# A change to a kernel

A Trainium2 kernel in Tile. Each change is traced through the code before it is run; then its result is given, and at the end why.

## The inputs

From the reference program:

~~~python
D_MODEL = 1024
BATCH = 1
SEQ = 512
DEPTH = 1
GRID_W = 64
EPS = 1e-6
D_CONV = 1024
CONV_WIDTH = 3
N_HEADS = 8
N_KV_HEADS = 2
HEAD_DIM = 128
AXIS_DIM = HEAD_DIM // 2
ROPE_THETA = 10000.0
Q_BLOCK = 128
D_Q = N_HEADS * HEAD_DIM
D_KV = N_KV_HEADS * HEAD_DIM
N_GROUPS = 8
EXPERTS_PER_GROUP = 8
N_EXPERTS = N_GROUPS * EXPERTS_PER_GROUP
TOP_K = 2
D_EXPERT = 512
MOE_BLOCK = 128
IN_SPLITS = (D_CONV, D_CONV, D_CONV, D_Q, D_KV, D_KV, D_MODEL, D_MODEL)
D_IN = D_CONV * 3 + D_Q + 2 * D_KV + 2 * D_MODEL
kernel_name = "hybrid_conv_attn_hiermoe_block"
_drawn_inputs = setup_inputs
def setup_inputs(seed: int = 0) -> dict:
    key = jax.random.key(seed)
    ks = jax.random.split(key, 16)
    def nrm(k, shape, scale):
        return jax.random.normal(k, shape, jnp.float32) * scale
    return {
        "x": nrm(ks[0], (BATCH, SEQ, D_MODEL), 1.0),
        "norm1_g": 1.0 + nrm(ks[1], (DEPTH, D_MODEL), 0.02),
        "w_in": nrm(ks[2], (DEPTH, D_MODEL, D_IN), D_MODEL ** -0.5),
        "conv_w": nrm(ks[3], (DEPTH, CONV_WIDTH, D_CONV), CONV_WIDTH ** -0.5),
        "q_norm_g": 1.0 + nrm(ks[4], (DEPTH, HEAD_DIM), 0.02),
        "k_norm_g": 1.0 + nrm(ks[5], (DEPTH, HEAD_DIM), 0.02),
        "w_conv_out": nrm(ks[6], (DEPTH, D_CONV, D_MODEL), D_CONV ** -0.5),
        "w_attn_out": nrm(ks[7], (DEPTH, D_Q, D_MODEL), D_Q ** -0.5),
        "w_o": nrm(ks[8], (DEPTH, D_MODEL, D_MODEL), D_MODEL ** -0.5),
        "norm2_g": 1.0 + nrm(ks[9], (DEPTH, D_MODEL), 0.02),
        "w_group": nrm(ks[10], (DEPTH, D_MODEL, N_GROUPS), D_MODEL ** -0.5),
        "w_router": nrm(ks[11], (DEPTH, D_MODEL, N_EXPERTS), D_MODEL ** -0.5),
        "w1": nrm(ks[12], (DEPTH, N_EXPERTS, D_MODEL, D_EXPERT), D_MODEL ** -0.5),
        "w3": nrm(ks[13], (DEPTH, N_EXPERTS, D_MODEL, D_EXPERT), D_MODEL ** -0.5),
        "w2": nrm(ks[14], (DEPTH, N_EXPERTS, D_EXPERT, D_MODEL), D_EXPERT ** -0.5),
    }
def setup_inputs(seed=0):
    import zlib
    import numpy as np
    out = dict(_drawn_inputs(seed))
    spreads = {}
    factors = {'q_norm_g': 8.0, 'k_norm_g': 8.0, 'norm2_g': 2.994}
    for name, (base, spread) in spreads.items():
        noise = np.random.default_rng([zlib.crc32(name.encode()), seed]).standard_normal(out[name].shape)
        drawn = base * np.exp(spread * noise) if base else spread * noise
        out[name] = __import__('jax').numpy.asarray(drawn.astype(out[name].dtype))
    for name, factor in factors.items():
        out[name] = (out[name] * factor).astype(out[name].dtype)
    return out
~~~

## The kernel

This version passes the check below.

~~~python
from contextlib import ExitStack
import numpy as np
import concourse.bass as bass
import concourse.tile as tile
from concourse import mybir
from concourse.masks import make_identity
from concourse._compat import with_exitstack
F32 = mybir.dt.float32
F32R = mybir.dt.float32r
BF16 = mybir.dt.bfloat16
I32 = mybir.dt.int32
AF = mybir.ActivationFunctionType
OP = mybir.AluOpType
AX = mybir.AxisListType.X
PSUM = bass.MemoryType.PSUM
P = 128
T = 512
NT = T // P
D = 1024
NK = D // P
HD = 128
NH = 8
NKV = 2
EPS = 1e-6
NE = 64
NG = 8
FE = 512
CAP = 32
LOADS = (0, 1, 2, 4, 5)
CUTS = (0, 256, 512, 768, 1024)
OVB = 128
C_CB, C_CC, C_CX, C_Q, C_K, C_V, C_GC, C_GA = 0, 1024, 2048, 3072, 4096, 4352, 4608, 5632
@with_exitstack
def block_kernel(ctx, tc, x, norm1_g, w_in, conv_w, q_norm_g, k_norm_g, w_conv_out,
                 w_attn_out, w_o, norm2_g, w_group, w_router, w1, w3, w2, rope, out):
    nc = tc.nc
    V, A, G, TE = nc.vector, nc.scalar, nc.gpsimd, nc.tensor
    x = x[0]
    out = out[0]
    w_in, w_conv_out, w_attn_out, w_o = w_in[0], w_conv_out[0], w_attn_out[0], w_o[0]
    w1, w3, w2 = w1[0], w3[0], w2[0]
    cst = ctx.enter_context(tc.tile_pool(name="cst", bufs=1))
    big = ctx.enter_context(tc.tile_pool(name="big", bufs=1))
    ps = ctx.enter_context(tc.tile_pool(name="ps", bufs=1, space=PSUM))
    def slot(i, shape, dt, name):
        return big.tile(shape, dt, tag=f"s{i}", name=name)
    def octet(i, dt, name):
        whole = slot(i, [P, NK, T], dt, name)
        return lambda k: whole[:, k, :]
    def bank(i, name):
        return ps.tile([P, 512], F32, tag=f"b{i}", name=name)
    def ring(ids):
        n = [0]
        def take(name):
            n[0] += 1
            return bank(ids[(n[0] - 1) % len(ids)], name)
        return take
    pa, psx, pt = ring((0, 1, 2, 3)), ring((4, 5)), ring((6, 7))
    def mm(o, l, r, start, stop):
        return TE.matmul(o, l, r, start=start, stop=stop)
    xt = cst.tile([P, NT, D], F32, name="xt")
    def load_x(t):
        nc.sync.dma_start(xt[:, t, :], x[t * P:(t + 1) * P, :])
    load_x(0)
    load_x(1)
    g1 = cst.tile([P, NK], F32, name="g1")
    A.dma_start(g1, norm1_g[0].rearrange("(k p) -> p k", p=P), allow_slow_non_contiguous=True)
    identr = cst.tile([P, P], F32R, name="identr")
    ident = identr.bitcast(F32)
    ones = cst.tile([P, 1], F32, name="ones")
    V.memset(ones, 1.0)
    nhalf = cst.tile([P, NT], F32, name="nhalf")
    V.memset(nhalf, -0.5)
    warm = cst.tile([P, 1], F32, name="warm")
    g2 = cst.tile([P, NK], F32, name="g2")
    g2j = cst.tile([P, NK], F32, name="g2j")
    cw = cst.tile([P, 3, NK], F32, name="cw")
    wr = cst.tile([P, NK, NG + NE], F32, name="wr")
    gp = {nm: cst.tile([P, 2], F32, name=f"gp{nm}") for nm in "kq"}
    def load_constants():
        for nm, src in (("k", k_norm_g), ("q", q_norm_g)):
            g = src[0].rearrange("(i two) -> two i", two=2)
            for h in range(2):
                for j in range(2):
                    nc.sync.dma_start(gp[nm][h * 64:(h + 1) * 64, j:j + 1], g[(h + j) % 2, :, None],
                                      allow_slow_non_contiguous=True)
        nc.sync.dma_start(cw, conv_w[0].rearrange("w (k p) -> p w k", p=P), allow_slow_non_contiguous=True)
        nc.sync.dma_start(g2, norm2_g[0].rearrange("(k p) -> p k", p=P), allow_slow_non_contiguous=True)
        nc.sync.dma_start(g2j, norm2_g[0].rearrange("(p j) -> p j", j=NK))
        nc.sync.dma_start(wr[:, :, 0:NG], w_group[0].rearrange("(k p) e -> p k e", p=P))
        nc.sync.dma_start(wr[:, :, NG:], w_router[0].rearrange("(k p) e -> p k e", p=P))
        G.tensor_tensor(wr, wr, g2[:, :, None].to_broadcast([P, NK, NG + NE]), op=OP.mult)
    mixer = ExitStack()
    pools = {}
    def open_pool(stack, nm):
        pools[nm] = stack.enter_context(tc.tile_pool(name=nm, bufs=1))
    open_pool(mixer, "wk")
    open_pool(mixer, "st")
    def wtile(name, tag="w", bufs=4, shape=None, dt=F32):
        return pools["wk"].tile(shape or [P, T], dt, tag=tag, name=name, bufs=bufs)
    rp = wtile("rp", "rp", 1, [P, 2, T])
    eye = wtile("eye")[:, :P]
    with tc.high_priority():
        make_identity(nc, eye)
        V.tensor_copy(identr, eye)
    late_x = [lambda: (load_x(2), load_x(3)), lambda: None]
    iog = cst.tile([P, NG], F32, name="iog")
    G.iota(iog, pattern=[[1, NG]], base=-NG, channel_multiplier=0, allow_small_or_imprecise_dtypes=True)
    io32 = cst.tile([P, CAP], F32, name="io32")
    G.iota(io32, pattern=[[1, CAP]], base=0, channel_multiplier=0, allow_small_or_imprecise_dtypes=True)
    iorow = wtile("iorow")[:, :P]
    G.iota(iorow, pattern=[[1, P]], base=0, channel_multiplier=-1, allow_small_or_imprecise_dtypes=True)
    tri = cst.tile([P, P], BF16, name="tri")
    V.tensor_scalar(tri, iorow, 0.0, None, op0=OP.is_gt)
    onesb = cst.tile([P, 1], BF16, name="onesb")
    V.memset(onesb, 1.0)
    def stage(src, perm=False):
        shape = [P, src.shape[1], src.shape[2]]
        raw = pools["st"].tile(shape, F32, tag="raw", name="raw", bufs=2)
        nc.sync.dma_start(raw, src)
        if late_x:
            late_x.pop()()
        wh = pools["st"].tile(shape, F32R, tag="wh", name="wh", bufs=2)
        wl = pools["st"].tile(shape, F32R, tag="wl", name="wl", bufs=2)
        r, h, l = raw, wh, wl
        if perm:
            r = r.rearrange("p k (i two) -> p k two i", two=2)
            h = h.rearrange("p k (two i) -> p k two i", two=2)
            l = l.rearrange("p k (two i) -> p k two i", two=2)
        A.copy(h, r)
        V.tensor_tensor(l, r, h.bitcast(F32), op=OP.subtract)
        return wh, wl
    def cols(w, c0, n=P, k0=0, k1=NK, perm=False):
        return w.rearrange("(k p) c -> p k c", p=P)[:, k0:k1, c0:c0 + n], perm
    def proj(o, wt, m):
        wh, wl = wt
        for k in range(NK):
            mh, ml = m(k)
            mm(o, wh[:, k, :], mh, k == 0, False)
            mm(o, wh[:, k, :], ml, False, False)
            mm(o, wl[:, k, :], mh, False, k == NK - 1)
    def split(h, l, full):
        A.copy(h, full)
        V.tensor_tensor(l, full, h.bitcast(F32), op=OP.subtract)
    units = []
    def unit(fn, src=None):
        units.append((fn, src))
    def run_units(ahead=1):
        todo = [i for i, (_, src) in enumerate(units) if src is not None]
        ready = {}
        for i, (fn, src) in enumerate(units):
            while todo and (todo[0] <= i or len([j for j in ready if j > i]) < ahead):
                j = todo.pop(0)
                ready[j] = stage(*units[j][1])
            if src is None:
                fn()
            else:
                fn(ready.pop(i))
        units.clear()
    uH, uL = (slot(i, [P, NK, T], F32R, f"u{i}") for i in (0, 1))
    def u(k):
        return uH[:, k, :], uL[:, k, :]
    ss = cst.tile([P, NT], F32, name="ss")
    var = cst.tile([P, NT], F32, name="var")
    rstd = cst.tile([P, NT], F32, name="rstd")
    diags = {}
    def norm_stat(t):
        c = slice(t, t + 1)
        sq = wtile("sq", "q", 1, [P, D])
        A.activation(sq, xt[:, t, :], AF.Square, accum_out=ss[:, c])
        V.tensor_scalar(var[:, c], ss[:, c], 1.0 / D, EPS, op0=OP.mult, op1=OP.add)
        G.tensor_tensor(rstd[:, c], var[:, c], nhalf[:, c], op=OP.pow)
    def norm_diag(t):
        diags[t] = wtile("diag", "z", 1, [P, 4, P])[:, 0, :]
        V.tensor_scalar(diags[t], ident, rstd[:, t:t + 1], None, op0=OP.mult)
    def norm_in(t):
        dg = diags.pop(t)
        for b in range(2):
            tp = pt("tpu")
            tpv = tp.rearrange("p (k c) -> p k c", k=4)
            for k in range(4):
                mm(tpv[:, k, :], xt[:, t, (4 * b + k) * P:(4 * b + k + 1) * P], dg, True, True)
            f = wtile("f")
            fv = f.rearrange("p (k c) -> p k c", k=4)
            V.tensor_tensor(fv, tpv, g1[:, 4 * b:4 * b + 4, None].to_broadcast([P, 4, P]), op=OP.mult)
            h = uH[:, 4 * b:4 * b + 4, t * P:(t + 1) * P]
            l = uL[:, 4 * b:4 * b + 4, t * P:(t + 1) * P]
            A.copy(h, fv)
            (G if b else V).tensor_tensor(l, fv, h.bitcast(F32), op=OP.subtract)
    rk = slot(6, [P, 4, T], F32, "rk")
    def rope_tables_in():
        nc.sync.dma_start(rk[:, 2:4, :], rope.rearrange("a p t -> p a t"))
        load_constants()
        for nm, dst in (("k", rk), ("q", rp)):
            for j in range(2):
                V.tensor_scalar(dst[:, j, :], rk[:, 2 + j, :], gp[nm][:, j:j + 1], None, op0=OP.mult)
    def rope_apply(o, tab):
        xw = wtile("xw")
        A.copy(xw[64:128, :], o[0:64, :])
        A.copy(xw[0:64, :], o[64:128, :])
        sq = wtile("sq")
        A.activation(sq, o, AF.Square)
        f = wtile("f")
        V.tensor_tensor(f, o, tab[:, 0, :], op=OP.mult)
        G.tensor_tensor(xw, xw, tab[:, 1, :], op=OP.mult)
        V.tensor_tensor(f, f, xw, op=OP.add)
        return f, sq
    def norm_rstd(sq):
        st_ps = pt("st_ps")
        for t in range(NT):
            mm(st_ps[:, t:t + 1], sq[:, t * P:(t + 1) * P], ones[:, 0:1], True, True)
        r = wtile("r", "r", 2, [P, 3, NT])
        V.tensor_scalar(r[:, 0, :], st_ps[:, 0:NT], 1.0 / HD, EPS, op0=OP.mult, op1=OP.add)
        G.tensor_tensor(r[:, 1, :], r[:, 0, :], nhalf, op=OP.pow)
        return r
    kv = slot(2, [P, 4, 1024], F32R, "kv")
    kH, kL, vH, vL = (kv[:, i, :] for i in range(4))
    vacc = []
    def v_unit(half):
        def f(wt):
            if half == 0:
                vacc.extend(pa("o_v") for _ in range(NT))
            for t in range(NT):
                if half == 0:
                    if t + 2 < NT:
                        norm_stat(t + 2)
                    norm_in(t)
                    if t + 2 < NT:
                        norm_diag(t + 2)
                o = vacc[t]
                c = slice(t * P, (t + 1) * P)
                for k in range(4):
                    kk = 4 * half + k
                    mh, ml = u(kk)
                    mm(o[:, :256], mh[:, c], wt[0][:, k, :], kk == 0, False)
                    mm(o[:, :256], ml[:, c], wt[0][:, k, :], False, False)
                    mm(o[:, :256], mh[:, c], wt[1][:, k, :], False, kk == NK - 1)
                if half == 1:
                    split(vH[:, t * 256:(t + 1) * 256], vL[:, t * 256:(t + 1) * 256], o[:, :256])
            if half == 0:
                rope_tables_in()
        unit(f, cols(w_in, C_V, 256, 4 * half, 4 * half + 4))
    kpart = {}
    def k_unit(g):
        def f(wt):
            o = pa("o_k")
            proj(o, wt, u)
            kpart[g] = rope_apply(o, rk)
        unit(f, cols(w_in, C_K + g * HD, perm=True))
    def k_norm_unit(g):
        def f():
            fk, sq = kpart.pop(g)
            r = norm_rstd(sq)
            bc = pt("bc")
            for t in range(NT):
                mm(bc[:, t * P:(t + 1) * P], r[:, 1, t:t + 1].to_broadcast([P, P]), ident, True, True)
            V.tensor_tensor(fk, fk, bc, op=OP.mult)
            split(kH[:, g * T:(g + 1) * T], kL[:, g * T:(g + 1) * T], fk)
        unit(f)
    OH, OL = octet(3, F32R, "OH"), octet(4, F32R, "OL")
    heads = {}
    def q_unit(h):
        def f(wt):
            o = pa("o_q")
            proj(o, wt, u)
            fq, sq = rope_apply(o, rp)
            q = wtile("q", "q", 1, [P, 2, T], F32R)
            split(q[:, 0], q[:, 1], fq)
            heads[h] = (q, sq)
        unit(f, cols(w_in, C_Q + h * HD, perm=True))
    def rstd_unit(h):
        def f():
            q, sq = heads.pop(h)
            r = norm_rstd(sq)
            V.tensor_scalar(r[:, 2, :], r[:, 1, :], -float(HD) ** -0.5, None, op0=OP.mult)
            V.tensor_scalar(r[:, 1, :], r[:, 1, :], float(HD) ** -0.5, None, op0=OP.mult)
            heads[h] = (q, r, [])
        unit(f)
    def score(h, t):
        q, r, ps_ = heads[h]
        kc = slice((h // 4) * T, (h // 4 + 1) * T)
        c = slice(t * P, (t + 1) * P)
        s = pa("s")
        mm(s, q[:, 0, c], kH[:, kc], True, False)
        mm(s, q[:, 0, c], kL[:, kc], False, False)
        mm(s, q[:, 1, c], kH[:, kc], False, True)
        m = wtile("m", "m", 8, [P, 4])
        V.reduce_max(m[:, 0:1], s, axis=AX)
        V.tensor_scalar(m[:, 1:2], m[:, 0:1], r[:, 2, t:t + 1], None, op0=OP.mult)
        if not soft:
            soft.append(slot(5, [P, 2, NT, T], F32, "p"))
        p = soft[0][:, h % 2, t, :]
        A.activation(p, s, AF.Exp, bias=m[:, 1:2], scale=r[:, 1, t:t + 1], accum_out=m[:, 2:3])
        V.reciprocal(m[:, 3:4], m[:, 2:3])
        V.tensor_scalar(p, p, m[:, 3:4], None, op0=OP.mult)
        ps_.append(p)
    pps, soft = {}, []
    def turn(h, t):
        if t == 0:
            pps[h] = slot(6, [P, 2, NT, T], F32R, "pp")
        p = heads[h][2][t]
        c = slice(t * P, (t + 1) * P)
        tp = (psx if t % 2 else pt)("tp_p")
        tpv = tp.rearrange("p (k c) -> p k c", k=4)
        for k in range(4):
            TE.transpose(tpv[:, k, :], p[:, k * P:(k + 1) * P], ident)
        hi = pps[h][:, 0, :, c]
        A.copy(hi, tpv)
        V.tensor_tensor(pps[h][:, 1, :, c], tpv, hi.bitcast(F32), op=OP.subtract)
    def turn_score_unit(h, half):
        def f():
            for t in (2 * half, 2 * half + 1):
                if h >= 0:
                    turn(h, t)
                if h + 1 < NH:
                    score(h + 1, t)
        unit(f)
    def pv_unit(h):
        g = h // 4
        def f():
            heads.pop(h)
            pp = pps.pop(h)
            o = pa("o_pv")
            for k in range(4):
                vc = slice(k * 256 + g * HD, k * 256 + (g + 1) * HD)
                mm(o, vH[:, vc], pp[:, 0, k, :], k == 0, False)
                mm(o, vH[:, vc], pp[:, 1, k, :], False, False)
                mm(o, vL[:, vc], pp[:, 0, k, :], False, k == 3)
            split(OH(h), OL(h), o)
        unit(f)
    cbH, cbL = octet(7, F32R, "cbH"), octet(8, F32R, "cbL")
    conv = {}
    def cbz(k):
        return cbH(k), cbL(k)
    def cc_unit(k):
        def f(wt):
            o = pa("o_cc")
            proj(o, wt, u)
            conv[k] = wtile("cc", "z", 1)
            A.copy(conv[k], o)
        unit(f, cols(w_in, C_CC + k * P))
    def cx_unit(k):
        def f(wt):
            o = pa("o_cx")
            proj(o, wt, u)
            m, z = wtile("mz"), conv[k]
            V.tensor_tensor(m, o, z, op=OP.mult)
            V.tensor_scalar(z, m, cw[:, 1, k:k + 1], None, op0=OP.mult)
            V.scalar_tensor_tensor(z[:, 1:T], m[:, 0:T - 1], cw[:, 0, k:k + 1], z[:, 1:T], op0=OP.mult, op1=OP.add)
            V.scalar_tensor_tensor(z[:, 0:T - 1], m[:, 1:T], cw[:, 2, k:k + 1], z[:, 0:T - 1],
                                   op0=OP.mult, op1=OP.add)
        unit(f, cols(w_in, C_CX + k * P))
    def cb_unit(k):
        def f(wt):
            o = pa("o_cb")
            proj(o, wt, u)
            fz = wtile("f")
            V.tensor_tensor(fz, o, conv.pop(k), op=OP.mult)
            split(*cbz(k), fz)
        unit(f, cols(w_in, C_CB + k * P))
    fillers = [(fn, k) for k in range(NK) for fn in (cc_unit, cx_unit, cb_unit)]
    def fill(n=1):
        for _ in range(n):
            if fillers:
                fn, k = fillers.pop(0)
                fn(k)
    for t in range(2):
        with tc.high_priority():
            norm_stat(t)
            norm_diag(t)
    v_unit(0)
    v_unit(1)
    k_unit(0)
    k_unit(1)
    k_norm_unit(0)
    fill()
    k_norm_unit(1)
    for h in range(-1, NH):
        if h + 1 < NH:
            q_unit(h + 1)
            fill()
            rstd_unit(h + 1)
        turn_score_unit(h, 0)
        fill()
        turn_score_unit(h, 1)
        if h >= 0:
            fill()
            pv_unit(h)
    gates = {}
    def gate_unit(nm, i, c0, k):
        def f(wt):
            o = pa("o_g")
            proj(o, wt, u)
            if nm not in gates:
                gates[nm] = octet(i, F32, nm)
            A.activation(gates[nm](k), o, AF.Sigmoid)
        unit(f, cols(w_in, c0 + k * P))
    def yc_unit(k):
        def f(wt):
            o = pa("o_yc")
            proj(o, wt, cbz)
            g = gates["gc"](k)
            V.tensor_tensor(g, o, g, op=OP.mult)
        unit(f, cols(w_conv_out, k * P))
    merged = []
    def m_of(k):
        return merged[k // 4][:, 0, k % 4, :], merged[k // 4][:, 1, k % 4, :]
    def ya_unit(k):
        def f(wt):
            o = pa("o_ya")
            proj(o, wt, lambda j: (OH(j), OL(j)))
            if not merged:
                merged.extend(slot(7 + i, [P, 2, 4, T], F32R, f"m{i}") for i in range(2))
            fm = wtile("f")
            V.tensor_tensor(fm, o, gates["ga"](k), op=OP.mult)
            G.tensor_tensor(fm, fm, gates["gc"](k), op=OP.add)
            split(*m_of(k), fm)
        unit(f, cols(w_attn_out, k * P))
    ss2 = cst.tile([P, 2, NT], F32, name="ss2")
    NL = NG + NE
    lps = []
    oacc = []
    oh = {}
    def o_mm(t, n, kk):
        wh, wl = oh[kk]
        mh, ml = m_of(kk)
        c = slice(t * P, (t + 1) * P)
        nsl = slice(n * 512, (n + 1) * 512)
        o = oacc[2 * t + n]
        mm(o, mh[:, c], wh[:, 0, nsl], kk == 0, False)
        mm(o, ml[:, c], wh[:, 0, nsl], False, False)
        mm(o, mh[:, c], wl[:, 0, nsl], False, kk == NK - 1)
    tb = ring((1, 2, 3))
    def x1_add(t, n):
        nsl = slice(n * 512, (n + 1) * 512)
        V.tensor_tensor(xt[:, t, nsl], oacc[2 * t + n], xt[:, t, nsl], op=OP.add)
    def x1_sumsq(t, n):
        A.activation(wtile("sq1"), xt[:, t, n * 512:(n + 1) * 512], AF.Square, accum_out=ss2[:, n, t:t + 1])
    def logits(t, n):
        tp = tb("tp_x")
        tpv = tp.rearrange("p (k c) -> p k c", k=4)
        for k in range(4):
            TE.transpose(tpv[:, k, :], xt[:, t, n * 512 + k * P:n * 512 + (k + 1) * P], ident)
        xT = wtile("xT", "w")
        xTv = xT.rearrange("p (k c) -> p k c", k=4)
        A.copy(xTv, tpv)
        if not lps:
            lps.append(bank(0, "lps"))
        for k in range(4):
            mm(lps[0][:, t * NL:(t + 1) * NL], xTv[:, k, :], wr[:, 4 * n + k, :], n == 0 and k == 0, n == 1 and k == 3)
    def o_unit(kk):
        def f(wt):
            oh[kk] = wt
            if kk == 0:
                oacc.extend(bank(i, "o_o") for i in range(8))
            if kk < NK - 2:
                for t in range(NT):
                    for n in range(2):
                        o_mm(t, n, kk)
            elif kk == NK - 1:
                A.activation(warm, gates["ga"](NK - 1)[:, 0:1], AF.Exp)
                def last(t, n):
                    for j in (NK - 2, NK - 1):
                        o_mm(t, n, j)
                    x1_add(t, n)
                def logits_of(t):
                    for n in range(2):
                        logits(t, n)
                        x1_sumsq(t, n)
                last(0, 0), last(0, 1)
                last(1, 0), last(1, 1)
                logits_of(0)
                last(2, 0), last(2, 1)
                logits_of(1)
                last(3, 0)
                logits_of(2)
                last(3, 1)
                logits(3, 0)
                logits(3, 1)
                x1_sumsq(3, 0)
                x1_sumsq(3, 1)
        unit(f, (w_o.rearrange("(k p) c -> p k c", p=P)[:, kk:kk + 1, :], False))
    order = [5, 0, 1, 3, 4, 2, 6, 7, 8]
    names = ("w1", "w3", "w2")
    wtiles = {}
    def weight_tile(i):
        shape = [P, 4, D] if i % 3 == 2 else [P, NK, FE]
        nm = f"{names[i % 3]}_{i // 3}"
        if i == len(order):
            return pools["mp"].tile(shape, F32, tag="acc", name=nm)
        return slot(order[(i if i < len(order) else i - 1) % len(order)], shape, F32, nm)
    def weight_source(i, e):
        if i % 3 == 2:
            return w2[e].rearrange("(p c) d -> p c d", c=4)
        return (w1, w3)[i % 3][e].rearrange("(p j) f -> p j f", j=NK)
    def rows(tile):
        return [tile[:, k, :] for k in range(tile.shape[1])]
    def load_weight(i):
        src = weight_source(i, i // 3)
        tile = weight_tile(i)
        cuts = CUTS if i == 3 * NE - 1 else (0, src.shape[2])
        for c0, c1 in zip(cuts, cuts[1:]):
            nc.sync.dma_start(tile[:, :, c0:c1], src[:, :, c0:c1])
        wtiles[i] = rows(tile)
    def load_unit(i):
        unit(lambda: load_weight(i))
    load_unit(0)
    for k in range(NK):
        gate_unit("gc", 2, C_GC, k)
        yc_unit(k)
    for k in range(NK):
        gate_unit("ga", 6, C_GA, k)
    for k in range(NK):
        ya_unit(k)
        if k in (1, 3):
            load_unit(1 + k // 2)
    nload = 3
    for kk in range(NK):
        o_unit(kk)
        if kk in LOADS:
            load_unit(nload)
            nload += 1
    run_units()
    mixer.close()
    open_pool(ctx, "mp")
    mp = pools["mp"]
    while nload < 10:
        load_weight(nload)
        nload += 1
    V.tensor_tensor(ss, ss2[:, 0, :], ss2[:, 1, :], op=OP.add)
    V.tensor_scalar(var, ss, 1.0 / D, EPS, op0=OP.mult, op1=OP.add)
    rstd2 = cst.tile([P, NT], F32, name="rstd2")
    G.tensor_tensor(rstd2, var, nhalf, op=OP.pow)
    lv = lps[0][:, :NT * NL].rearrange("p (t e) -> p t e", t=NT)
    lgr = lv[:, :, 0:NG]
    lex = lv[:, :, NG:].rearrange("p t (g j) -> p t g j", g=NG)
    small = [P, NT, NG]
    wide = [P, NT, NG, NG]
    def mt(nm, shape=None, dt=F32):
        return mp.tile(shape or small, dt, name=nm)
    def row_max(v, nm):
        mx = mt(f"mx{nm}", [P, NT])
        V.reduce_max(mx, v, axis=AX)
        return mx
    def first_onehot(v, nm, mx=None):
        mx = mx or row_max(v, nm)
        e = mt(f"oh{nm}")
        V.tensor_tensor(e, v, mx[:, :, None].to_broadcast(small), op=OP.is_ge)
        V.tensor_tensor(e, e, iog[:, None, :].to_broadcast(small), op=OP.mult)
        im = mt(f"im{nm}", [P, NT])
        V.tensor_reduce(im, e, axis=AX, op=OP.min)
        V.tensor_tensor(e, iog[:, None, :].to_broadcast(small), im[:, :, None].to_broadcast(small), op=OP.is_equal)
        return mx, e
    mg = row_max(lgr, "g")
    M0 = mt("M0", [P, NT, 1], BF16)
    f0 = mt("f0", [P, NT, 1])
    gt0 = mt("gt0")
    V.tensor_copy(f0, lex[:, :, 0, 0:1])
    V.tensor_tensor(gt0, lex[:, :, 0, :], f0.to_broadcast(small), op=OP.is_gt)
    V.reduce_sum(f0[:, :, 0], gt0, axis=AX)
    V.tensor_tensor(gt0[:, :, 0:1], lgr[:, :, 0:1], mg[:, :, None], op=OP.is_ge)
    V.scalar_tensor_tensor(M0, f0, 1.0, gt0[:, :, 0:1], op0=OP.is_le, op1=OP.mult)
    def keep_busy(n):
        for _ in range(n):
            tc.keep_in_program_order(mm(busy[:, 0:P], ident, xt[:, 0, 0:P], True, True))
    busy = pt("busy")
    keep_busy(8)
    def positions(mask, n, nm):
        o = psx(f"pos{nm}")
        for t in range(NT):
            for i in range(t):
                mm(o[:, t * n:(t + 1) * n], onesb.to_broadcast([P, P]), mask[:, i, :], i == 0, False)
            mm(o[:, t * n:(t + 1) * n], tri, mask[:, t, :], t == 0, True)
        r = mt(f"posm{nm}", [P, NT, n])
        V.tensor_scalar(r, mask, -4096.0, 4096.0, op0=OP.mult, op1=OP.add)
        V.tensor_tensor(r, r, o[:, :NT * n].rearrange("p (t e) -> p t e", t=NT), op=OP.add)
        return r
    shp = [P, NT, 4, CAP]
    pos0 = positions(M0, 1, "0")
    keep_busy(5)
    shp0 = [P, NT, CAP]
    pR0 = mp.tile(shp0, F32, tag="pR", name="pR0", bufs=2)
    V.tensor_tensor(pR0, pos0.to_broadcast(shp0), io32[:, None, :].to_broadcast(shp0), op=OP.is_equal)
    V.tensor_tensor(pR0, pR0, rstd2[:, :, None].to_broadcast(shp0), op=OP.mult)
    def gather_expert(pr_, first=False):
        o = (psx if first else pa)("o_x")
        for t in range(NT):
            for q in range(4):
                mm(o[32 * q:32 * q + 32, 0:256], pr_[:, t, :], xt[:, t, q * 256:(q + 1) * 256], t == 0, t == NT - 1)
        if first:
            keep_busy(3)
        return o
    def gathered(o):
        xs = mp.tile([P, NK, CAP], F32, tag="xs", name="xs", bufs=2)
        A.copy(xs, o[:, 0:256].rearrange("p (i j) -> p j i", j=NK))
        X = mp.tile([P, NK, CAP], F32, tag="X", name="X", bufs=2)
        V.transpose(X.rearrange("p j s -> p (j s)"), xs.rearrange("p j i -> p (j i)"))
        V.tensor_tensor(X, X, g2j[:, :, None].to_broadcast([P, NK, CAP]), op=OP.mult)
        return X
    X0 = gathered(gather_expert(pR0, True))
    _, og = first_onehot(lgr, "g", mg)
    pr = mt("pr", wide)
    V.tensor_tensor(pr.rearrange("p t j g -> p t g j"), lex, og[:, :, :, None].to_broadcast(wide), op=OP.mult)
    sel = mt("sel")
    V.reduce_sum(sel, pr, axis=AX)
    m1, o1 = first_onehot(sel, "1")
    V.scalar_tensor_tensor(sel, o1, -3.0e38, sel, op0=OP.mult, op1=OP.add)
    m2, o2 = first_onehot(sel, "2")
    oj = mt("oj")
    V.tensor_tensor(oj, o1, o2, op=OP.add)
    ex = mt("ex")
    V.tensor_tensor(ex, lgr, mg[:, :, None].to_broadcast(small), op=OP.subtract)
    V.tensor_tensor(ex, ex, rstd2[:, :, None].to_broadcast(small), op=OP.mult)
    A.activation(ex, ex, AF.Exp)
    wa = mt("wa", [P, NT])
    wb = mt("wb", [P, NT])
    V.tensor_tensor(wb, m2, m1, op=OP.subtract)
    V.tensor_tensor(wb, wb, rstd2, op=OP.mult)
    A.activation(wb, wb, AF.Exp)
    A.activation(warm, wb[:, 0:1], AF.Silu)
    M = mt("M", wide, BF16)
    V.tensor_tensor(M, og[:, :, :, None].to_broadcast(wide), oj[:, :, None, :].to_broadcast(wide), op=OP.mult)
    Mf = M.rearrange("p t g j -> p t (g j)")
    def finish_routing():
        posm = positions(Mf, NE, "")
        pg = mt("pg", [P, NT])
        V.reduce_sum(pg, ex, axis=AX)
        V.reciprocal(pg, pg)
        V.tensor_scalar(wa, wb, 1.0, None, op0=OP.add)
        V.reciprocal(wa, wa)
        V.tensor_tensor(wa, wa, pg, op=OP.mult)
        V.tensor_tensor(wb, wa, wb, op=OP.mult)
        V.tensor_tensor(o1, o1, wa[:, :, None].to_broadcast(small), op=OP.mult)
        V.tensor_tensor(o2, o2, wb[:, :, None].to_broadcast(small), op=OP.mult)
        V.tensor_tensor(o1, o1, o2, op=OP.add)
        W = pr
        V.tensor_tensor(W, og[:, :, :, None].to_broadcast(wide), o1[:, :, None, :].to_broadcast(wide), op=OP.mult)
        return posm, W.rearrange("p t g j -> p t (g j)")
    io128 = mp.tile([P, P], F32, name="io128")
    G.iota(io128, pattern=[[1, P]], base=0, channel_multiplier=0, allow_small_or_imprecise_dtypes=True)
    def overflow_table():
        trif = mp.tile([NE, NE], F32, name="trif")
        G.iota(trif, pattern=[[1, NE]], base=0, channel_multiplier=-1, allow_small_or_imprecise_dtypes=True)
        V.tensor_scalar(trif, trif, 0.0, None, op0=OP.is_ge)
        i64 = mp.tile([NE, NE], F32, name="i64")
        cnt_ps = psx("cnt_ps")
        for t in range(NT):
            mm(cnt_ps[:NE, 0:1], Mf[:, t, :], onesb, t == 0, t == NT - 1)
        cnt = mp.tile([NE, 4], F32, name="cnt")
        nblk = mp.tile([NE, 2], F32, name="nblk")
        V.tensor_copy(cnt[:, 0:1], cnt_ps[:NE, 0:1])
        for i in range(4):
            V.tensor_scalar(cnt[:, 1:2] if i else nblk[:, 0:1], cnt[:, 0:1], float(CAP + OVB * i), None, op0=OP.is_gt)
            if i:
                V.tensor_tensor(nblk[:, 0:1], nblk[:, 0:1], cnt[:, 1:2], op=OP.add)
        tab_ps = psx("tab_ps")
        mm(tab_ps[:NE, 0:1], trif, nblk[:, 0:1], True, True)
        V.tensor_copy(cnt[:, 2:3], tab_ps[:NE, 0:1])
        V.tensor_scalar(i64, io128[:NE, :NE], cnt[:, 2:3], None, op0=OP.is_ge)
        tab2 = psx("tab2")
        mm(tab2[:, 0:NE], ones[:NE, 0:1].to_broadcast([NE, P]), i64, True, True)
        mm(tab2[:, NE:2 * NE], nblk[:, 0:1].to_broadcast([NE, P]), i64, True, True)
        mm(tab2[:, 2 * NE:2 * NE + 1], ones[:NE, 0:1].to_broadcast([NE, P]), nblk[:, 0:1], True, True)
        ov_base = mp.tile([P, NE], F32, name="ov_base")
        V.tensor_tensor(ov_base, io128[:, :NE], tab2[:, NE:2 * NE], op=OP.subtract)
        V.tensor_scalar(ov_base, ov_base, float(OVB), float(CAP), op0=OP.mult, op1=OP.add)
        ov_tab = mp.tile([1, NE + 1], I32, name="ov_tab")
        V.tensor_scalar(ov_tab[:, 0:NE], tab2[0:1, 0:NE], float(NE - 1), None, op0=OP.min)
        V.tensor_copy(ov_tab[:, NE:NE + 1], tab2[0:1, 2 * NE:2 * NE + 1])
        return ov_base, ov_tab
    def gather(prv):
        X = mp.tile([P, NK, P], F32, tag="Y", name="Xo", bufs=2)
        for b in range(2):
            o = pa("o_x")
            ov = o.rearrange("p (k c) -> p k c", k=4)
            for j in range(4):
                for t in range(NT):
                    mm(ov[:, j, :], xt[:, t, 4 * b + j::NK], prv[:, t, :], t == 0, t == NT - 1)
            V.tensor_tensor(X[:, 4 * b:4 * b + 4, :], ov, g2j[:, 4 * b:4 * b + 4, None].to_broadcast([P, 4, P]),
                            op=OP.mult)
        return X
    def scatter_banks(pwv):
        tp = pt("tp_s")
        tpv = tp.rearrange("p (k c) -> p k c", k=4)
        for t in range(NT):
            TE.transpose(tpv[:, t, :], pwv[:, t, :], ident)
        return tpv
    def scatter_matrix(pwv):
        S = mp.tile([P, NT, P], F32, tag="S", name="S", bufs=1)
        A.copy(S, scatter_banks(pwv))
        return S
    def acc_at(t, n):
        return acc[:, t, n * 512:(n + 1) * 512]
    def combine_at(S, Y, t, n, first=False):
        nsl = slice(n * 512, (n + 1) * 512)
        o = pa("o_c")
        mm(o, S[:, t, :], Y[:, nsl], True, True)
        V.tensor_tensor(acc_at(t, n), o, xt[:, t, nsl] if first else acc_at(t, n), op=OP.add)
    def combine(S, Y, first=False):
        for t in range(NT):
            for n in range(2):
                combine_at(S, Y, t, n, first)
    def slots_of(posm, gq):
        p0 = mp.tile(shp, F32, tag="p0", name="p0")
        es = slice(4 * gq, 4 * gq + 4)
        for t in range(NT):
            V.tensor_tensor(p0[:, t], posm[:, t, es, None].to_broadcast(shp[:1] + shp[2:]),
                            io32[:, None, :].to_broadcast(shp[:1] + shp[2:]), op=OP.is_equal)
        return p0
    def weigh(p0, gq):
        es = slice(4 * gq, 4 * gq + 4)
        for t in range(NT):
            G.tensor_tensor(p0[:, t], p0[:, t], W[:, t, es, None].to_broadcast(shp[:1] + shp[2:]), op=OP.mult)
        return p0.rearrange("p t e s -> p t (e s)")
    def prepare_gather(p0, eng):
        pR = mp.tile([P, NT, P], F32, tag="pR", name="pR", bufs=2)
        eng.tensor_tensor(pR, p0.rearrange("p t e s -> p t (e s)"), rstd2[:, :, None].to_broadcast([P, NT, P]),
                        op=OP.mult)
        return [lambda el=el: gather_expert(pR[:, :, el * CAP:(el + 1) * CAP]) for el in range(4)]
    def hidden(X, a, b, meanwhile=None, take=None):
        h = (take or psx)("h")
        for o0, wt_ in ((0, a), (P, b)):
            for k in range(NK):
                for q in range(4):
                    (pin if take else (lambda i: i))(mm(h[32 * q:32 * q + 32, o0:o0 + P], X[:, k, :],
                       wt_[k][:, q * P:(q + 1) * P], k == 0, k == NK - 1))
        sg = mp.tile([P, P], F32, tag="sg", name="sg", bufs=2)
        A.activation(sg, h[:, 0:P], AF.Silu)
        sp = mp.tile([P, P], F32, tag="sp", name="sp", bufs=1)
        V.tensor_tensor(sp.rearrange("p (c i) -> p c i", c=4), h[:, P:2 * P].rearrange("p (i c) -> p c i", c=4),
                        sg.rearrange("p (i c) -> p c i", c=4), op=OP.mult)
        gt = mp.tile([P, P], F32, tag="gt", name="gt", bufs=2)
        V.transpose(gt, sp)
        o = meanwhile() if meanwhile else None
        return gt, o
    def expert(el, X, ws, Y, meanwhile):
        a, b, c = ws
        gt, o = hidden(X, a, b, meanwhile=meanwhile)
        X = gathered(o) if meanwhile else None
        y = psx("y")
        for k in range(4):
            for q in range(4):
                mm(y[32 * q:32 * q + 32, 0:256], gt[:, k * CAP:(k + 1) * CAP],
                   c[k][:, q * 256:(q + 1) * 256], k == 0, k == 3)
        for q in range(4):
            d = Y[el * CAP:(el + 1) * CAP, q * 256:(q + 1) * 256]
            A.copy(d, y[32 * q:32 * q + 32, 0:256])
        return X
    pin = tc.keep_in_program_order
    def combine_two(S, Y):
        for t in range(NT):
            for n in range(2):
                nsl = slice(n * 512, (n + 1) * 512)
                o = pa("o_c")
                mm(o, S[:2 * CAP, t, :], Y[:2 * CAP, nsl], True, True)
                V.tensor_tensor(acc_at(t, n), o, acc_at(t, n), op=OP.add)
    def last_scatter():
        p = slot(spare[0], [P, NT, 4, CAP], F32, "p_last")
        for t in range(NT):
            for i in range(2):
                e = NE - 2 + i
                half = [P, 2, CAP]
                V.tensor_tensor(p[:, t, 2 * i:2 * i + 2], posm[:, t, e:e + 1, None].to_broadcast(half),
                                io32[:, None, :].to_broadcast(half), op=OP.is_equal)
        pv = p.rearrange("p t e s -> p t (e s)")
        S = slot(spare[1], [P, NT, P], F32R, "S_last")
        A.copy(S, scatter_banks(pv))
        o = pt("w_last")
        for t in range(NT):
            mm(o[:, 0:2], pv[:, t, :], W[:, t, NE - 2:NE], t == 0, t == NT - 1)
        ws = mp.tile([P, 1], F32, name="w_last")
        for i in range(2):
            A.copy(ws[64 * i:64 * i + 64, :], o[64 * i:64 * i + 64, i:i + 1])
        return S, ws
    PIECES = list(zip(CUTS, CUTS[1:]))
    def last_two(i, gt, c, y, qs):
        for q in qs:
            c0, c1 = PIECES[q]
            for k in range(4):
                r = 64 * i + 32 * (k % 2)
                pin(mm(y[q // 2][r:r + 32, 256 * (q % 2):256 * (q % 2) + 256], gt[:, k * CAP:(k + 1) * CAP], c[k][:, c0:c1],
                       k < 2, k > 1))
    def finish_last(X, ws, gt2, c2, y, Sl, wl):
        a, b, c = ws
        kept = [bank(q, "o_k") for q in range(4)]
        for q, (c0, c1) in enumerate(PIECES):
            pin(mm(kept[q].rearrange("p (t c) -> p t c", t=2), ident, acc[:, 2:4, c0:c1], True, False))
        gt, _ = hidden(X, a, b, take=lambda nm: bank(7, nm))
        last_two(0, gt2, c2, y, (2, 3))
        hl = slot(spare[2], [P, 4, 2, 256], F32R, "y_last")
        ov = out.rearrange("(t p) d -> p t d", p=P)
        def out_of(q):
            last_two(1, gt, c, y, (q,))
            yq = y[q // 2][:, 256 * (q % 2):256 * (q % 2) + 256]
            pin(A.activation(hl[:, q, 0, :], yq, AF.Copy, scale=wl))
            pin(V.scalar_tensor_tensor(hl[:, q, 1, :], yq, wl, hl[:, q, 0, :].bitcast(F32), op0=OP.mult, op1=OP.subtract))
        def spread(q):
            c0, c1 = PIECES[q]
            o = bank(6 + q % 2, "o_c")
            for t in range(NT):
                d = (o if t < 2 else kept[q])[:, 256 * (t % 2):256 * (t % 2) + 256]
                pin(mm(d, Sl[:, t, :], hl[:, q, 0, :], t < 2, False))
                pin(mm(d, Sl[:, t, :], hl[:, q, 1, :], False, t != 2))
            for h, src in enumerate((o, kept[q])):
                d = acc[:, 2 * h:2 * h + 2, c0:c1]
                sv = src.rearrange("p (t c) -> p t c", t=2)
                if h:
                    pin(A.copy(d, sv))
                else:
                    pin(V.tensor_tensor(d, sv, d, op=OP.add))
                (A if h and q == 3 else nc.sync).dma_start(ov[:, 2 * h:2 * h + 2, c0:c1], d)
        out_of(0)
        for q in range(4):
            if q < 3:
                out_of(q + 1)
            spread(q)
    def store_at(t, n):
        nc.sync.dma_start(out[t * P:(t + 1) * P, n * 512:(n + 1) * 512], acc_at(t, n))
    def overflow(tiles):
        n = nc.values_load(ov_tab[0:1, NE:NE + 1], min_val=0, max_val=32)
        with tc.For_i(0, n, 1) as i:
            e = nc.values_load(ov_tab[0:1, bass.ds(i, 1)], min_val=0, max_val=NE - 1)
            p0 = mp.tile(shp, F32, tag="p0", name="p0o", bufs=1).rearrange("p t e s -> p t (e s)")
            pb = mp.tile([P, NT], F32, name="pb")
            V.tensor_scalar(pb, posm[:, :, bass.ds(e, 1)].rearrange("p t o -> p (t o)"),
                            ov_base[:, bass.ds(i, 1)], None, op0=OP.subtract)
            for t in range(NT):
                V.tensor_scalar(p0[:, t, :], io128, pb[:, t:t + 1], None, op0=OP.is_equal)
            pR = mp.tile([P, NT, P], F32, tag="pR", name="pRo", bufs=2)
            V.tensor_tensor(pR, p0, rstd2[:, :, None].to_broadcast([P, NT, P]), op=OP.mult)
            X = gather(pR)
            V.tensor_tensor(p0, p0, W[:, :, bass.ds(e, 1)].to_broadcast([P, NT, P]), op=OP.mult)
            S = scatter_matrix(p0)
            for i, w in enumerate((w1, w3, w2)):
                src = w[bass.ds(e, 1)].rearrange("o (c p) d -> p (o c) d" if i == 2 else "o (p j) f -> p (o j) f", p=P)
                nc.sync.dma_start(tiles[i], src)
            a, b, c = (rows(t) for t in tiles)
            h1, h3 = pa("h1o"), pa("h3o")
            for o, wt_ in ((h1, a), (h3, b)):
                for k in range(NK):
                    mm(o, X[:, k, :], wt_[k], k == 0, k == NK - 1)
            Y = mp.tile([P, D], F32, tag="Y", name="Yo", bufs=2)
            sg = mp.tile([P, FE], F32, tag="p0", name="sgo", bufs=1)
            A.activation(sg, h1, AF.Silu)
            V.tensor_tensor(sg, h3, sg, op=OP.mult)
            tp = pt("tp_o")
            for k in range(4):
                TE.transpose(tp[:, k * P:(k + 1) * P], sg[:, k * P:(k + 1) * P], ident)
            gt = mp.tile([P, FE], F32, tag="pR", name="gto", bufs=2)
            V.tensor_copy(gt, tp)
            for nn in range(2):
                o = pa("yo")
                nsl = slice(nn * 512, (nn + 1) * 512)
                for k in range(4):
                    mm(o, gt[:, k * P:(k + 1) * P], c[k][:, nsl], k == 0, k == 3)
                A.copy(Y[:, nsl], o)
            combine(S, Y)
            store()
    def store():
        for t in range(NT):
            for n in range(2):
                store_at(t, n)
    spare = [order[(3 * NE - 1 + i) % len(order)] for i in range(3)]
    acc = Y = None
    for e in range(NE):
        while nload < min(3 * e + 3, 3 * NE):
            load_weight(nload)
            nload += 1
        if e == 0:
            X = X0
        elif e % 4 == 0:
            S = scatter_matrix(weigh(p0, e // 4))
        elif e % 4 == 3 and e < NE - 1:
            p0 = slots_of(posm, e // 4 + 1)
            gathers = prepare_gather(p0, G)
        if e % 4 == 0:
            Y = mp.tile([P, D], F32, tag="Y", name="Y", bufs=2)
        ws = [wtiles.pop(3 * e + i) for i in range(3)]
        if e == NE - 1:
            finish_last(X, ws, gt2, c2, y2, Sl, wl)
            break
        if e == NE - 2:
            c2 = ws[2]
            gt2, o = hidden(X, ws[0], ws[1], meanwhile=gathers[3])
            X = gathered(o)
            y2 = [bank(4 + i, "y") for i in range(2)]
            last_two(0, gt2, c2, y2, (0, 1))
            continue
        X = expert(e % 4, X, ws, Y, gathers[(e + 1) % 4] if e else None)
        if e == NE - 3:
            combine_two(S, Y)
            Sl, wl = last_scatter()
        if e == 0:
            posm, W = finish_routing()
            p0 = slots_of(posm, 0)
            gathers = prepare_gather(p0, V)
            X = gathered(gathers[1]())
            S = scatter_matrix(weigh(p0, 0))
        if e == 3:
            acc = mp.tile([P, NT, D], F32, tag="acc", name="acc")
        if e % 4 == 3:
            combine(S, Y, e == 3)
        if e == 7:
            ov_base, ov_tab = overflow_table()
    overflow([slot(i, [P, 4, D] if i == 2 else [P, NK, FE], F32, f"ov{i}") for i in range(3)])
def rope_tables():
    rows = T // 64
    row = np.repeat(np.arange(rows, dtype=np.float32), 64)
    col = np.tile(np.arange(64, dtype=np.float32), rows)
    inv = (np.float32(10000.0) ** (-np.arange(0, 64, 2, dtype=np.float32) / np.float32(64))).astype(np.float32)
    ang = np.concatenate([row[:, None] * inv, col[:, None] * inv], axis=-1).astype(np.float32)
    c, s = np.cos(ang).T, np.sin(ang).T
    return np.ascontiguousarray(np.stack([np.concatenate([c, c]), np.concatenate([-s, s])]).astype(np.float32))
_INS = ['x', 'norm1_g', 'w_in', 'conv_w', 'q_norm_g', 'k_norm_g', 'w_conv_out', 'w_attn_out', 'w_o',
        'norm2_g', 'w_group', 'w_router', 'w1', 'w3', 'w2']
def kernel(**inputs):
    import concourse.bacc as bacc
    from concourse.bass_utils import run_bass_kernel_spmd
    nc = bacc.Bacc("TRN2", target_bir_lowering=False, num_devices=1)
    arrays, args = {}, []
    given = {n: np.ascontiguousarray(inputs[n]) for n in _INS}
    given["rope"] = rope_tables()
    for name, a in given.items():
        arrays[f"in_{name}"] = a
        args.append(nc.dram_tensor(f"in_{name}", a.shape, mybir.dt.from_np(a.dtype), kind="ExternalInput").ap())
    args.append(nc.dram_tensor("out_0", (1, T, D), F32, kind="ExternalOutput").ap())
    with tile.TileContext(nc) as tc:
        block_kernel(tc, *args)
    r = run_bass_kernel_spmd(nc, [arrays], core_ids=[0])
    return r.results[0]["out_0"]
~~~

## The check

Each version is built for the chip and then run in the instruction-level simulator with its race detector on. The run must end, and the outputs must be finite and agree with the reference within bounds. A version can fail by a data race, a semaphore race, a deadlock, NaN or inf, wrong values, a read of memory that it has not written, or a refusal by the build. The simulator fills memory that was never written with NaN and refuses most reads of bytes that still belong to an earlier tile. Tile gives a tile its slot at its first write; tiles of one tag take their slots in the order in which the code first writes them, while other ready work may be reordered; a deadlock over slots is found when the kernel is built.

## Change 1, to the kernel above

~~~diff
--- before.py
+++ after.py
@@ -62,7 +62,6 @@
     def load_x(t):
         nc.sync.dma_start(xt[:, t, :], x[t * P:(t + 1) * P, :])
     load_x(0)
-    load_x(1)
     g1 = cst.tile([P, NK], F32, name="g1")
     A.dma_start(g1, norm1_g[0].rearrange("(k p) -> p k", p=P), allow_slow_non_contiguous=True)
     identr = cst.tile([P, P], F32R, name="identr")
@@ -100,10 +99,11 @@
         return pools["wk"].tile(shape or [P, T], dt, tag=tag, name=name, bufs=bufs)
     rp = wtile("rp", "rp", 1, [P, 2, T])
     eye = wtile("eye")[:, :P]
+    pin = tc.keep_in_program_order
     with tc.high_priority():
         make_identity(nc, eye)
         V.tensor_copy(identr, eye)
-    late_x = [lambda: (load_x(2), load_x(3)), lambda: None]
+    late_x = [lambda: None, lambda: [load_x(t) for t in range(1, NT)]]
     iog = cst.tile([P, NG], F32, name="iog")
     G.iota(iog, pattern=[[1, NG]], base=-NG, channel_multiplier=0, allow_small_or_imprecise_dtypes=True)
     io32 = cst.tile([P, CAP], F32, name="io32")
@@ -163,23 +163,23 @@
     ss = cst.tile([P, NT], F32, name="ss")
     var = cst.tile([P, NT], F32, name="var")
     rstd = cst.tile([P, NT], F32, name="rstd")
-    diags = {}
+    xn = slot(8, [P, NT, D], F32, "xn")
     def norm_stat(t):
         c = slice(t, t + 1)
         sq = wtile("sq", "q", 1, [P, D])
         A.activation(sq, xt[:, t, :], AF.Square, accum_out=ss[:, c])
-        V.tensor_scalar(var[:, c], ss[:, c], 1.0 / D, EPS, op0=OP.mult, op1=OP.add)
+        i = V.tensor_scalar(var[:, c], ss[:, c], 1.0 / D, EPS, op0=OP.mult, op1=OP.add)
         G.tensor_tensor(rstd[:, c], var[:, c], nhalf[:, c], op=OP.pow)
-    def norm_diag(t):
-        diags[t] = wtile("diag", "z", 1, [P, 4, P])[:, 0, :]
-        V.tensor_scalar(diags[t], ident, rstd[:, t:t + 1], None, op0=OP.mult)
+        return i
+    def norm_scale(t):
+        return [V.tensor_scalar(xn[:, t, b * T:(b + 1) * T], xt[:, t, b * T:(b + 1) * T], rstd[:, t:t + 1], None,
+                                op0=OP.mult) for b in range(2)]
     def norm_in(t):
-        dg = diags.pop(t)
         for b in range(2):
             tp = pt("tpu")
             tpv = tp.rearrange("p (k c) -> p k c", k=4)
             for k in range(4):
-                mm(tpv[:, k, :], xt[:, t, (4 * b + k) * P:(4 * b + k + 1) * P], dg, True, True)
+                TE.transpose(tpv[:, k, :], xn[:, t, (4 * b + k) * P:(4 * b + k + 1) * P], ident)
             f = wtile("f")
             fv = f.rearrange("p (k c) -> p k c", k=4)
             V.tensor_tensor(fv, tpv, g1[:, 4 * b:4 * b + 4, None].to_broadcast([P, 4, P]), op=OP.mult)
@@ -226,7 +226,7 @@
                         norm_stat(t + 2)
                     norm_in(t)
                     if t + 2 < NT:
-                        norm_diag(t + 2)
+                        norm_scale(t + 2)
                 o = vacc[t]
                 c = slice(t * P, (t + 1) * P)
                 for k in range(4):
@@ -237,7 +237,7 @@
                     mm(o[:, :256], mh[:, c], wt[1][:, k, :], False, kk == NK - 1)
                 if half == 1:
                     split(vH[:, t * 256:(t + 1) * 256], vL[:, t * 256:(t + 1) * 256], o[:, :256])
-            if half == 0:
+            if half == 1:
                 rope_tables_in()
         unit(f, cols(w_in, C_V, 256, 4 * half, 4 * half + 4))
     kpart = {}
@@ -247,10 +247,14 @@
             proj(o, wt, u)
             kpart[g] = rope_apply(o, rk)
         unit(f, cols(w_in, C_K + g * HD, perm=True))
+    def k_stat_unit(g):
+        def f():
+            fk, sq = kpart.pop(g)
+            kpart[g] = fk, norm_rstd(sq)
+        unit(f)
     def k_norm_unit(g):
         def f():
-            fk, sq = kpart.pop(g)
-            r = norm_rstd(sq)
+            fk, r = kpart.pop(g)
             bc = pt("bc")
             for t in range(NT):
                 mm(bc[:, t * P:(t + 1) * P], r[:, 1, t:t + 1].to_broadcast([P, P]), ident, True, True)
@@ -366,14 +370,19 @@
                 fn(k)
     for t in range(2):
         with tc.high_priority():
-            norm_stat(t)
-            norm_diag(t)
+            i = norm_stat(t)
+            j = norm_scale(t)
+            if t == 0:
+                pass
+                pass
     v_unit(0)
     v_unit(1)
     k_unit(0)
     k_unit(1)
+    k_stat_unit(0)
+    k_stat_unit(1)
+    fill()
     k_norm_unit(0)
-    fill()
     k_norm_unit(1)
     for h in range(-1, NH):
         if h + 1 < NH:
@@ -746,7 +755,6 @@
             d = Y[el * CAP:(el + 1) * CAP, q * 256:(q + 1) * 256]
             A.copy(d, y[32 * q:32 * q + 32, 0:256])
         return X
-    pin = tc.keep_in_program_order
     def combine_two(S, Y):
         for t in range(NT):
             for n in range(2):
~~~

### Trace

**Step 1. The hunks.**
- `load_x(1)` is removed from the head. Only `xt[:, 0, :]` is loaded there.
- `pin` is defined earlier; its later definition is removed.
- `late_x` becomes `[lambda: None, lambda: [load_x(t) for t in range(1, NT)]]`. This touches `xt[:, 1:4, :]`.
- `diags` goes. `xn = slot(8, [P, NT, D], F32, "xn")` takes tag `s8`, shared with `cbL`.
- `norm_stat` returns an instruction. `norm_diag` becomes `norm_scale`, which writes `xn` and no longer uses tag `z`.
- `norm_in` transposes `xn` against `ident` into banks 6 and 7.
- `rope_tables_in()` moves from the end of half 0 to the end of half 1.
- `k_stat_unit` splits off `norm_rstd`, with tag `r` (2 buffers) and the `pt` banks.
- The head loop calls `norm_stat` and `norm_scale`, plus two `pass` lines.

**Step 2. Who writes `xt[:, 1, :]`, and when?** The only writer before the mixer's end is `load_x(1)`. It now sits in the second entry of `late_x`. `late_x.pop()()` takes from the end, so the first pop runs `[load_x(t) for t in range(1, NT)]`, giving t = 1, 2, 3. The second pop runs the empty lambda.

That pop stands inside `stage`, after `nc.sync.dma_start(raw, src)`. `stage` is called only from `run_units`, at `ready[j] = stage(*units[j][1])`. `run_units()` is called once, after the `o_unit` loop. `unit(fn, src)` itself only does `units.append((fn, src))`. So `v_unit(0)` issues no DMA when it is called, and `load_x(1)` is emitted only on the first `stage` call inside `run_units()`.

**Step 3. Who reads `xt[:, 1, :]` first?** The head loop is plain Python, not inside a unit:

`for t in range(2):` / `with tc.high_priority():` / `i = norm_stat(t)` / `j = norm_scale(t)`

- Trip t = 0: `A.activation(sq, xt[:, 0, :], AF.Square, accum_out=ss[:, 0:1])`. The bytes come from `load_x(0)`, which stays at the head and is earlier in the code. This trip is sound.
- Trip t = 1: `A.activation(sq, xt[:, 1, :], AF.Square, accum_out=ss[:, 1:2])`. At this point in the code `load_x(0)` is the only write to `xt`. No instruction has written bytes 4096 to 8191 of `xt` in each partition.

`norm_scale(1)` reads the same bytes, in `xt[:, 1, 0:512]` and `xt[:, 1, 512:1024]`.

Could dependency tracking move the load ahead of the read? Dependencies follow the order of tracing. A read traced before a write makes the write wait for the read, so `load_x(1)` must wait for both `norm_stat(1)` and `norm_scale(1)`. Reordering of ready work therefore cannot mend it, and the high priority of the reading block does not matter either.

In the earlier version `load_x(1)` stood at the head, before this loop, and `late_x` held only t = 2 and 3. Those are read by `norm_stat(t + 2)` inside `v_unit`'s function, after the first stages. Here row block 1 has been moved behind a reader that was not moved.

**Step 4. What do those bytes hold?** `xt` is the first tile of `cst`, with one buffer, and it gets its slot at `load_x(0)`. No earlier tile wrote the region, so the simulator's fill for unwritten memory is NaN. `ss[:, 1:2]`, `var`, `rstd[:, 1:2]` and `xn[:, 1, :]` would all follow from it, then `uH` and `uL` for tokens 128 to 255, and then K and V for every token. The first event is the read of never-written memory at the t = 1 Square; the NaN downstream is its consequence.

**Step 5. Row blocks 2 and 3.** `norm_stat(2)` runs in the function of `v_unit(0)`. In `run_units` at i = 0, `todo[0] <= i` forces one stage, which pops the loading lambda. With nothing ready beyond i = 0, the look-ahead condition forces a second stage, which pops the empty lambda. Only then is `fn` called, so the loads of 2 and 3 precede their readers.

**Step 6. `xn` and `cbL` on `s8`.** `xn` needs 4 × 1024 × 4 = 16384 bytes per partition, and `cbL` 8 × 512 × 4 = 16384, so the slot does not grow. The last read of `xn` is the t = 3 transposes in `v_unit(0)`. `cbL` is first written in `cb_unit(0)`, the third filler, which comes after `k_norm_unit(1)`. Nothing that reads `xn` depends on `cbL`, so the hand-over closes.

**Step 7. The transposes.** `TE.transpose(tpv[:, k, :], xn[...], ident)` has fp32 input and an fp32 bank, 128 by 128. The PSUM page of the Trainium skill says transposes write the input dtype uncast, and the output tile is F32, so the types agree. Four 512-byte column ranges fill one 2 KiB bank, and none accumulates. `ident` is the bitcast of `identr`, written by `V.tensor_copy(identr, eye)` beforehand.

**Step 8. The rope move.** `k_unit(0)` is the first reader of `rk`, after `v_unit(1)`; `rp` is first read in `q_unit(0)`, and `cw` in `cx_unit(0)`. All three are written at the end of half 1, which is earlier.

**Step 9. Slots after the `k_stat_unit` split.** Two `r` tiles are live through `k_norm_unit(0)` and `k_norm_unit(1)`; the third comes in `rstd_unit(0)`, after both have been read. In tag `w`, the `f` of `k_unit(1)` may need the slot of the first `sq`, whose readers are the matmuls of `k_stat_unit(0)`. Those do not need that `f`, so no cycle forms. Banks 6 and 7 alternate st, st, bc, bc, each read before its reuse. `pin` is defined ahead of all its users.

**Step 10. Weighing.** One fault is certain on every schedule: `norm_stat(1)` reads `xt[:, 1, :]` before any write of it in the code, and the sole load is ordered after that read. NaN would be the later symptom of the same fault. Nothing in the other hunks comes earlier. The forecast is a failure by a read of never-written memory.

Verdict before the run: it reads memory that it has not written, or goes out of bounds (chance of passing: 3 in 100).

### Result

The version read memory that it had not written, or went out of bounds.

~~~text
RuntimeError: Attempt to read data for sbuf tensor xt_64 (id: 6) accessed memory that's uninitialized
~~~

## Trying a fix

Steps 2 and 3 found this fault. The tensor `xt_64` (id: 6) in the message is the tile `xt`, and its uninitialized bytes are row block 1, read by the head's `norm_stat(1)`. A repair must trace that reader after `load_x(1)`; moving it into `v_unit(0)` keeps the deferred load.

~~~diff
--- before.py
+++ after.py
@@ -221,4 +221,6 @@
             if half == 0:
                 vacc.extend(pa("o_v") for _ in range(NT))
+                norm_stat(1)
+                norm_scale(1)
             for t in range(NT):
                 if half == 0:
@@ -369,5 +371,5 @@
                 fn, k = fillers.pop(0)
                 fn(k)
-    for t in range(2):
+    for t in range(1):
         with tc.high_priority():
             i = norm_stat(t)
~~~

`run_units` stages `v_unit(0)` before calling its function, so the loads of row blocks 1 to 3 are traced before every reader. `norm_stat(1)` and `norm_scale(1)` still precede `norm_in(1)`. The single `q` buffer passes through blocks 0, 1, 2 and 3 in code order, and no tile or byte is added. A fault hidden behind the first, in the `s8` hand-over or the `w` slots after the split, remains possible but finds no support in the code. Chance of passing: 91 in 100.

The patched version passed the check.

The run confirms the patch in the simulator; the patched version was not run on a chip. It cures the fault and keeps the deferred loads of blocks 1 to 3. Block 1's statistics and scaling give up their `tc.high_priority()` and their place in the head. Restoring `load_x(1)` there would be another place to mend. The pass covers the `s8` hand-over and the `w` slots only together with the other hunks; no run tested one alone.

## Why change 1 failed

Tile takes dependencies in traced order: a load traced after a read waits for that read instead of feeding it. Plain code ahead of `run_units()` is traced before anything that `stage` pops. Before the change, the two-trip loop, which called `norm_stat(t)` and `norm_diag(t)`, was protected by `load_x(1)` at the head.

A chip would be harmed: the Square and the scaling would use whatever SBUF held, since the load comes after them.

The trace in hindsight. The forecast was right. Steps 2 and 3 decided it, by the true cause.

Step 2 is false in "The only writer before the mixer's end": `x1_add` also writes `xt`, in the last `o_unit`, before `mixer.close()`. Step 4 is false in "K and V for every token": the projections, `norm_rstd` and `bc` keep the blocks of 128 tokens apart, so only tokens 128 to 255 would be NaN there; the scores spread it. Step 8 is false in "`k_unit(0)` is the first reader of `rk`": `rope_tables_in` reads `rk[:, 2 + j, :]` first; its closing stands.

No step rested on left-out lines. The patched version leaves the `xn` slot, the transposes, the rope move and `k_stat_unit` as they are, so its pass supports the closings of steps 6 to 9 in the simulator.

To carry over. When a load is moved into a callback that runs at a deferred stage, find when that callback is called and check that every reader that needs the loaded values of a moved slice is traced after it, especially readers in plain code outside the deferred units.
